# A change to a kernel

A Trainium2 kernel in raw Bass. Each change is traced through the code before it is run; then its result is given, and at the end why.

## The inputs

From the reference program:

~~~python
D_MODEL = 1024
BATCH = 1
SEQ = 512
DEPTH = 2
GRID_W = 64
CTX_LEN = 256
EPS = 1e-6
ROPE_BASE = 10000.0
Q_BLOCK = 128
NEG_INF = -1e30
A_HEADS = 4
A_NOPE = 128
A_ROPE = 64
A_V = 128
A_Q_RANK = 256
A_KV_RANK = 128
B_HEADS = 8
B_KV_HEADS = 2
B_HD = 64
WINDOW = 128
C_HEADS = 4
C_DK = 64
C_DV = 128
C_DECAY_RANK = 16
C_DECAY_TEMP = 16.0
C_CHUNK = 64
D_HEADS = 4
D_KV_HEADS = 2
D_HD = 128
N_BRANCH = 4
BRANCH_W = 512
D_FF = 4 * D_MODEL
A_COLS = A_Q_RANK + A_KV_RANK + A_ROPE
B_COLS = (B_HEADS + 2 * B_KV_HEADS) * B_HD
C_COLS = 2 * C_HEADS * C_DK + 2 * C_HEADS * C_DV + 2 * C_DECAY_RANK
D_COLS = (D_HEADS + 2 * D_KV_HEADS) * D_HD
GATE_COLS = N_BRANCH * D_MODEL
IN_SPLITS = (A_COLS, B_COLS, C_COLS, D_COLS, GATE_COLS)
IN_COLS = A_COLS + B_COLS + C_COLS + D_COLS + GATE_COLS
kernel_name = 'hybrid_parallel_mixer_flow_block'
_drawn_inputs = setup_inputs
def setup_inputs(seed: int = 0) -> dict:
    key = jax.random.key(seed)
    ks = jax.random.split(key, 24)
    f32 = jnp.float32
    L, D = DEPTH, D_MODEL
    def nrm(k, shape, scale):
        return jax.random.normal(k, shape, f32) * scale
    def gain(k, shape):
        return 1.0 + 0.05 * jax.random.normal(k, shape, f32)
    return {
        'x': nrm(ks[0], (BATCH, SEQ, D), 1.0),
        'c': nrm(ks[1], (BATCH, D), 1.0),
        'ctx': nrm(ks[2], (BATCH, CTX_LEN, D), 1.0),
        'c_ctx': nrm(ks[3], (D,), 1.0),
        'ada_w': nrm(ks[4], (L, D, 6 * D), 0.5 * D ** -0.5),
        'ada_b': nrm(ks[5], (L, 6 * D), 0.01),
        'norm1_w': gain(ks[6], (L, D)),
        'norm2_w': gain(ks[7], (L, D)),
        'w_in': nrm(ks[8], (L, D, IN_COLS), D ** -0.5),
        'mla_q_norm_w': gain(ks[9], (L, A_Q_RANK)),
        'mla_w_uq': nrm(ks[10], (L, A_Q_RANK, A_HEADS * (A_NOPE + A_ROPE)), A_Q_RANK ** -0.5),
        'mla_kv_norm_w': gain(ks[11], (L, A_KV_RANK)),
        'mla_w_ukv': nrm(ks[12], (L, A_KV_RANK, A_HEADS * (A_NOPE + A_V)), A_KV_RANK ** -0.5),
        'swa_sink': nrm(ks[13], (L, B_HEADS), 1.0),
        'gla_w_decay': nrm(ks[14], (L, 2, C_DECAY_RANK, C_HEADS * C_DK), C_DECAY_RANK ** -0.5),
        'gla_b_decay': nrm(ks[15], (L, 2, C_HEADS * C_DK), 0.01),
        'gla_norm_w': gain(ks[16], (L, C_DV)),
        'gqa_q_norm_w': gain(ks[17], (L, D_HD)),
        'gqa_k_norm_w': gain(ks[18], (L, D_HD)),
        'w_branch': nrm(ks[19], (L, N_BRANCH, BRANCH_W, D), BRANCH_W ** -0.5),
        'w_o': nrm(ks[20], (L, D, D), D ** -0.5),
        'mlp_w1': nrm(ks[21], (L, D, D_FF), D ** -0.5),
        'mlp_w2': nrm(ks[22], (L, D_FF, D), D_FF ** -0.5),
        'final_norm_w': gain(ks[23], (D,)),
    }
def setup_inputs(seed=0):
    import zlib
    import numpy as np
    out = dict(_drawn_inputs(seed))
    spreads = {}
    factors = {'norm1_w': 3.5,
     'mla_q_norm_w': 8.0,
     'mla_kv_norm_w': 8.0,
     'swa_sink': 64.0,
     'gla_b_decay': 8.0,
     'gla_norm_w': 7.152,
     'gqa_q_norm_w': 8.0,
     'gqa_k_norm_w': 8.0}
    for name, (base, spread) in spreads.items():
        noise = np.random.default_rng([zlib.crc32(name.encode()), seed]).standard_normal(out[name].shape)
        drawn = base * np.exp(spread * noise) if base else spread * noise
        out[name] = __import__('jax').numpy.asarray(drawn.astype(out[name].dtype))
    for name, factor in factors.items():
        out[name] = (out[name] * factor).astype(out[name].dtype)
    return out
~~~

## The kernel

This version passes the check below. Parts that the changes do not touch are left out, as marked.

~~~python
import numpy as np
import concourse.bass as bass
from concourse import mybir
from contextlib import ExitStack, contextmanager
P = 128
D_MODEL, SEQ, CTX, DEPTH, GRID_W = 1024, 512, 256, 2, 64
T = SEQ + CTX
KT = D_MODEL // P
NB, LB = T // P, SEQ // P
EPS, ROPE_BASE, NEG_INF = 1e-6, 10000.0, -1e30
A_HEADS, A_NOPE, A_ROPE, A_V, A_Q_RANK, A_KV_RANK = 4, 128, 64, 128, 256, 128
B_HEADS, B_KV, B_HD, WINDOW = 8, 2, 64, 128
B_GROUP = B_HEADS // B_KV
C_HEADS, C_DK, C_DV, C_RANK, C_TEMP = 4, 64, 128, 16, 16.0
# ... lines 15 to 20 left out
B0 = A0 + A_Q_RANK + A_KV_RANK + A_ROPE
# ... lines 22 to 29 left out
BRANCH_INDEX = {"A": 0, "B": 1, "C": 2, "D": 3}
ADA_TILES = 6 * D_MODEL // P
ADA_FIRST = 2 * KT
ADA_PER_GROUP = ADA_TILES // (D_FF // D_MODEL)
N_GATE = N_BRANCH * KT
MOD_SHIFT1, MOD_SCALE1, MOD_GATE1, MOD_SHIFT2, MOD_SCALE2, MOD_GATE2 = (KT * n for n in range(6))
# ... lines 36 to 42 stand in the diff
N_PROJ = {b: len(PROJ[b]) for b in BRANCHES}
LEVEL_GATES, WHOLE_GATES = 12, (1, 2)
LATER_GATES = ({"C": LEVEL_GATES + 5 * WHOLE_GATES[0], "A": 3, "B": 8, "D": 4},
               {"C": LEVEL_GATES + 5 * WHOLE_GATES[1], "A": 2, "B": 5, "D": 3})
FIRST_GATE = [{b: sum(n_gates[a] for a in BRANCHES[:n]) for n, b in enumerate(BRANCHES)} for n_gates in LATER_GATES]
COL, N_COLS = {}, 0
for _name, _n in (("ada_b", ADA_TILES), ("norm1", KT), ("norm2", KT), ("final", KT), ("a_q", 2), ("a_kv", 1),
                  ("c_norm", 1), ("d_q", 1), ("d_k", 1), ("c_bias", C_HEADS), ("sink", B_HEADS)):
# ... lines 51 to 53 left out
    def __init__(self, sem, unit=1, half=False, credit=0):
        self.sem, self.unit, self.half, self.credit = sem, unit, half, credit
# ... lines 56 to 60 left out
    def next(self, sig, n=1):
        if self.turn is None:
            self.taken[sig] = self.taken.get(sig, 0) + n
            return self.taken[sig] * sig.unit + sig.credit
        self.body[sig] = self.body.get(sig, 0) + n
        first = (self.taken.get(sig, 0) + self.body[sig]) * sig.unit + sig.credit
        return self.turn * (self.per_turn(sig) * sig.unit) + first
# ... lines 68 to 90 left out
    def next(self, slot, sig):
        free = self.last(slot)
        self.declared[sig] = self.declared.get(sig, 0) + 1
        self.held[slot] = (sig.sem, self.declared[sig] + sig.credit)
        return free
    def job_before_last(self, counts, x, sig):
        before = self.declared.get(sig, 0) + sig.credit - 1 + x
# ... lines 98 to 102 left out
def build(nc, w_ada, w8, w_gate, w_merge, xT, cvec, cols_d, small_d, wdec_d, tabs_d, const_d, glamask_d, winmask_d, out):
# ... lines 104 to 106 left out
    with ctx:
        ROW, N_ROWS = T * 4, 53
# ... lines 109 to 112 left out
        def at(name, shape, dt, offset):
            return nc.alloc_sbuf_tensor_at(name, [P] + shape, dt, offset=arena_at + offset)
        def rows(name, first, n, dt=f32):
            return at(name, [n, T], dt, first * ROW)
        R_X, R_H, R_M, R_Y, R_S = 0, KT, 3 * KT, 4 * KT, 5 * KT
        X = rows("X", R_X, KT)
# ... lines 119 to 124 left out
        XS = rows("XS", R_X, KT)
        SS = rows("SS", R_S, N_ROWS - R_S)
# ... lines 127 to 129 left out
        V = rows("V", R_X, 4)
# ... lines 131 to 140 left out
        for k in range(2):
            raw.append(at(f"raw{k}", [KT, P], f32, offset + k * KT * P * 4))
            wh.append(at(f"wh{k}", [KT, P], f32r, offset + (2 + 2 * k) * KT * P * 4))
            wl.append(at(f"wl{k}", [KT, P], f32r, offset + (3 + 2 * k) * KT * P * 4))
        offset += 6 * KT * P * 4
        ada_g_raw = [at(f"ada_g_raw{k}", [KT, P], f32, offset + k * D_MODEL * 4) for k in range(2)]
        offset += 2 * D_MODEL * 4
        mod_g_t = [at(f"mod_g_t{k}", [P], f32, offset + k * P * 4) for k in range(2)]
        offset += 2 * P * 4
        logits_out = at("logits_out", [T], f32, offset)
        offset += T * 4
# ... lines 152 to 158 stand in the diff
            return t
        ident_all, ones = const("ident", [P + 2]), const("ones", [P])
        ident, sel = ident_all[:, 0:P], ident_all[:, P:P + 2]
        cs_wide = const("cs_wide", [KT, 32])
        tab = const("tab", [2 * SEQ + P])
        glamask = const("glamask", [len(LEVELS), P])
        winmask = const("winmask", [2, P])
# ... lines 166 to 168 left out
        cv, cs = const("cv", [KT * 2]), const("cs", [KT * 2])
        epsc = const("epsc", [1])
        negmax, sums, sink_e = const("negmax", [4]), const("sums", [4]), const("sink_e", [4])
# ... lines 172 to 177 stand in the diff
        level_at = [slot[2][:, 0:SEQ], slot[2][:, SEQ:2 * SEQ]]
        level_ctx_at = [slot[3][:, 0:CTX], slot[3][:, CTX:2 * CTX]]
        later = slot[3][:, SEQ:2 * SEQ]
# ... lines 181 to 184 left out
        def sig(name, **kw):
            return Signal(ctx.enter_context(nc.semaphore(name)), **kw)
        raw_full = [sig(f"raw_full{k}", unit=16, half=True) for k in range(2)]
        ada_full = [sig(f"ada_full{k}", unit=16, half=True) for k in range(2)]
# ... lines 189 to 194 stand in the diff
        job_done = sig("job_done")
        logits_copied, logits_saved = sig("logits_copied"), sig("logits_saved", unit=16)
        logits_back = [sig(f"logits_back{k}", unit=16) for k in range(2)]
# ... lines 198 to 210 left out
        copied, r_read, tr_done = sig("copied"), sig("r_read"), sig("tr_done")
        normed, rot_done, rot_read, roped = sig("normed"), sig("rot_done"), sig("rot_read"), sig("roped")
# ... lines 213 to 228 left out
            return ((0, SEQ), (SEQ, T)) if n == T else ((0, SEQ),)
        def sides(n):
            return ((0, SEQ, 0), (SEQ, T, 1)) if n == T else ((0, SEQ, 0),)
# ... lines 232 to 237 stand in the diff
            tiles = []
            nq = queries(layer) // P
            if branch == "B":
                for g in range(B_KV):
                    for n in range(nq):
                        keys = [m for m in (n - 1, n, n + 1) if 0 <= m < LB] if n < LB else []
                        for j in range(B_GROUP):
                            tiles.append(dict(last=j == B_GROUP - 1, first=j == 0, g=g, j=j, n=n, keys=keys + list(range(LB, NB)),
                                              lat=len(keys), col=j * P, width=B_GROUP * P))
# ... lines 247 to 256 left out
            return C_HEADS if branch == "C" else sum(t["last"] for t in attention_tiles(branch, layer))
        def score_span(branch, tile):
            if branch == "B":
                return SEQ - tile["lat"] * P, T
            return (0, T) if len(tile["keys"]) == NB else (SEQ, T)
        def key_units(tile):
            n = len(tile["keys"])
# ... lines 264 to 282 left out
        EARLY = next(n for n, (kind, j) in enumerate(PROJ["C"]) if kind == "v")
        EARLY_COPIES = sum(kind != "r" for kind, _ in PROJ["C"][:EARLY])
        def decay_slot(h):
            return slot[0 if h else 1]
        LAG = 3
        EXP_AND_LN = "natural_log_exp_and_others"
        SCALE = {"A": (A_NOPE + A_ROPE) ** -0.5, "B": B_HD ** -0.5, "D": D_HD ** -0.5}
# ... lines 290 to 299 stand in the diff
        acc, qi, ki, kit = SS[:, 7, :], SS[:, 8, :], SS[:, 9, :], SS[:, 10, :]
        state = at("state", [NB, P], f32, (R_S + 11) * ROW)
        def level_buffer(n):
            return (n + 1) % 2
        QR, KN = XS[:, 3:5, :], [XS[:, 5, :], XS[:, 6, :], XS[:, 7, :], SS[:, 8, :]]
# ... lines 305 to 314 stand in the diff
        def output_parts(branch, tile, dst):
            if branch == "B":
                g, n = tile["g"], tile["n"]
                src = values_at[0:B_HD, 0:tile["width"]].rearrange("p (a o s) -> p o a s", o=2, s=P)
                return [(dst[odd * B_HD:(odd + 1) * B_HD, 2 * g:2 * g + 2, n * P:(n + 1) * P], src[:, odd, :, :]) for odd in range(2)]
            return [(dst[:, tile["h"], tile["q0"]:tile["q0"] + tile["width"]], values_at[:, 0:tile["width"]])]
# ... lines 321 to 328 left out
        def _(sp):
            def tile(src, dst, full, p, size):
                sp.dma_start(dst[p][:, 0:size, :], src).then_inc(full[p].sem, 16)
            for dst, src in ((cv[:, :], cvec), (cols[:, :, :], cols_d), (ident_all[:, :], const_d)):
                sp.dma_start(dst, src).then_inc(consts_in.sem, 16)
# ... lines 334 to 336 left out
            for c in range(FIRST_PIECES):
                for a in range(2):
                    src = w_ada[a * KT + 2 * c:a * KT + 2 * c + 2].rearrange("t p k n -> p t k n")
                    sp.dma_start(ada_first[c][:, 2 * a:2 * a + 2, :, :], src).then_inc(ada_first_full[c].sem, 16)
# ... lines 341 to 400 left out
        def _(pool):
# ... lines 402 to 407 left out
            def tables(b, layer):
                if b == "C":
                    pool.dma_start(tab[64:64 + 2 * C_RANK, 0:C_HEADS * P], wdec_d[layer]).then_inc(tab_in.sem, 16)
                else:
                    pool.dma_start(tab[:, :], tabs_d[1 if b == "D" else 0]).then_inc(tab_in.sem, 16)
                if b == "A":
                    pool.dma_start(w_small[:, :], small_d[layer]).then_inc(small_in.sem, 16)
            for layer in range(DEPTH):
                nq = queries(layer)
                if layer == 0:
                    for dst, src in ((glamask[:, :, :], glamask_d), (winmask[:, :, :], winmask_d)):
                        pool.dma_start(dst, src).then_inc(masks_in.sem, 16)
# ... lines 420 to 424 left out
                for b, after in zip(BRANCHES, BRANCHES[1:] + "M"):
                    if b == "C":
                        pool.wait_ge(copied.sem, w.next(copied, COPIES["C"] + (OTHER_COPIES if layer else 0)))
# ... lines 428 to 447 left out
        def _(pe):
# ... lines 449 to 451 left out
            def mm(dst, lhsT, rhs, start=True, stop=True):
                return pe.matmul(dst, lhsT, rhs, start=start, stop=stop)
# ... lines 454 to 473 left out
            def first_modulation(c):
                pe.wait_ge(*slots.next(2 + c // 2, mod_t_ready))
                pe.wait_ge(ada_first_full[c].sem, w.next(ada_first_full[c], 2))
                dst = slot[2 + c // 2][:, (c % 2) * SEQ:(c % 2 + 1) * SEQ].rearrange("p (a s) -> p a s", s=P)
# ... lines 478 to 481 left out
            def first_columns(c):
                pe.wait_ge(*slots.next(c // 2, mod_read))
                pe.wait_ge(mod_t_ready.sem, w.next(mod_t_ready))
                for t in range(4):
                    at = (c % 2) * SEQ + 2 * t
# ... lines 487 to 518 left out
            def ones_sum(where, src, n, release, first=True, last=True):
                if first:
                    pe.wait_ge(*slots.next(where, release))
                for lo, hi in chunks(n):
                    ins = mm(slot[where][:, lo:hi], ones[:, :], src[:, lo:hi], start=first, stop=last)
# ... lines 524 to 530 left out
            def later_gate(layer, g, part, first_k, end_k):
# ... lines 532 to 545 left out
                dst, lo, hi = (later[:, 0:SEQ], 0, SEQ) if part == 0 else (later[:, 0:CTX], SEQ, T)
# ... lines 547 to 604 left out
            def project(branch, nq):
                plan = PROJ[branch]
                for n in range(len(plan) + 1):
# ... lines 608 to 631 left out
                        ones_sum(beside, SQ["D"][(n - 1) % 2], nq if kind == "q" else T, ln_read).then_inc(sum_done.sem, 1)
                    elif branch == "A":
                        pe.wait_ge(squared.sem, w.next(squared))
                        if kind == "cq":
                            ones_sum(1, SQ["A"][j], nq, ln_read, j == 0, j == 1).then_inc(sum_done.sem, 1)
                        else:
                            ones_sum(3, SQ["A"][0], T, ln_read).then_inc(sum_done.sem, 1)
# ... lines 639 to 641 left out
            def branch_c(layer, nq):
                nc_q = nq // P
                pe.wait_ge(copied.sem, w.next(copied, COPIES["C"] - EARLY_COPIES))
                chain_begins()
                steps = later_steps("C", layer, C_HEADS * (len(LEVELS) + 1))
# ... lines 647 to 660 left out
                for h in range(C_HEADS):
# ... lines 662 to 665 left out
                    transposes("c0", slot[0], ki, NB, kt_copied).then_inc(kt_done.sem, 1)
# ... lines 667 to 707 left out
            def branch_a(nq):
# ... lines 709 to 714 left out
                for n, (kind, h) in enumerate(order):
                    where = 2 * (n % 2)
                    pe.wait_ge(*slots.next(f"c{where}", copied))
# ... lines 718 to 724 left out
                for h in range(A_HEADS):
                    where = 2 * (h % 2)
                    pe.wait_ge(*slots.next(f"c{where}", copied))
# ... lines 728 to 730 left out
                for n in range(NB):
                    where = 2 * (n % 2)
                    pe.wait_ge(*slots.next(f"c{where}", copied))
                    mm(slot[where][:, 0:A_HEADS * A_V], XS[:, 2, n * P:(n + 1) * P],
                       w_ukv[:, A_HEADS:2 * A_HEADS, :]).then_inc(proj_done.sem, 1)
                pe.wait_ge(copied.sem, w.next(copied, COPIES["A"]))
                for j in range(2):
                    chain_rotate(j, QR[:, j, :])
                pe.wait_ge(roped.sem, w.next(roped, 4))
                chain_over(("c0", "c2", ("rotated", 0), ("rotated", 1)))
            def attention(branch, layer):
# ... lines 742 to 746 left out
                for i in range(len(tiles) + LAG + 1):
                    if i < len(tiles):
                        tile = tiles[i]
                        out_s = slot[i % 2]
                        pe.wait_ge(*slots.next(f"c{i % 2}", exp_ready))
                        a, b = score_span(branch, tile)
                        n = tile["n"]
# ... lines 754 to 768 stand in the diff
                                if hi <= a:
                                    continue
                                if branch == "A":
                                    part = slice((h % 2) * A_ROPE, (h % 2 + 1) * A_ROPE)
                                    mm(out_s[:, lo:hi], QY[:, h, qs_], KN[h][:, lo:hi], start=True, stop=False)
                                    last = mm(out_s[:, lo:hi], QR[part, h // 2, qs_], KR[part, lo:hi], start=False, stop=True)
                                else:
                                    last = mm(out_s[:, lo:hi], QY[:, h, qs_], KD[:, h // (D_HEADS // D_KV), lo:hi])
# ... lines 777 to 779 left out
                    if i > LAG and tiles[i - LAG - 1]["last"]:
# ... lines 781 to 784 left out
                        for x, m in enumerate(tile["keys"]):
                            pt = PT[branch][:, x, 0:tile["width"]]
                            flags = dict(start=x == 0, stop=x == len(tile["keys"]) - 1)
# ... lines 788 to 848 left out
            for layer in range(DEPTH):
# ... lines 850 to 855 left out
                for b in BRANCHES:
                    if b in "BD":
                        pe.wait_ge(tab_in.sem, w.next(tab_in))
                    project(b, nq)
                    if b == "C":
# ... lines 861 to 868 stand in the diff
                    if b != "C":
                        attention(b, layer)
                    merge(b, layer, nq, outputs(b, layer))
# ... lines 872 to 876 left out
        def _(act):
# ... lines 878 to 880 left out
            def done(ins):
                ins.then_inc(act_own.sem, 1)
                act.wait_ge(act_own.sem, w.next(act_own))
            def high(n, p):
                act.wait_ge(raw_full[p].sem, w.next(raw_full[p]))
                size = SIZES[jobs[0] // N_JOBS][n]
                act.activation(wh[p][:, 0:size, :], raw[p][:, 0:size, :], ACT.Copy).then_inc(high_done.sem, 1)
# ... lines 888 to 901 left out
            def rsqrt(src, n, dim, rstd, sums_to_take=1):
                act.wait_ge(sum_done.sem, w.next(sum_done, sums_to_take))
                act.activation(rstd[:, 0:n], src[:, 0:n], ACT.Ln, scale=1.0 / dim, bias=epsc[:, 0:1]).then_inc(ln_read.sem, 1)
# ... lines 905 to 909 left out
            def later_out(layer, part):
# ... lines 911 to 917 left out
                dst, src = (logits_out[:, 0:SEQ], later[:, 0:SEQ]) if part == 0 else (logits_out[:, SEQ:T], later[:, 0:CTX])
                act.activation(dst, src, ACT.Copy).then_inc(logits_copied.sem, 1)
# ... lines 920 to 923 left out
            def later_ada_out(bank):
                g = kept[0]
                act.activation(mod_g_t[g % 2][:, :], bank[:, CTX:CTX + P], ACT.Copy).then_inc(ada_g_copied.sem, 1)
                if g > 0:
                    act.activation(mod[:, ADA_FIRST + g - 1, :], bank[:, CTX + P:CTX + P + 2], ACT.Copy).then_inc(column_read.sem, 1)
            def whole_out(layer, i, more):
# ... lines 930 to 933 left out
                act.activation(logits_out[:, 0:SEQ], level_at[i], ACT.Copy).then_inc(logits_copied.sem, 1)
                if layer == 0:
                    act.activation(logits_out[:, SEQ:T], beside[:, 0:CTX], ACT.Copy).then_inc(logits_copied.sem, 1)
# ... lines 937 to 943 left out
            def norm(n, gain, shift_at, first=False):
# ... lines 945 to 951 left out
                for k in range(KT):
# ... lines 953 to 960 left out
                    act.activation(Hh[:, k, 0:n], tmp[:, k % 2, 0:n], ACT.Copy).then_inc(h_high.sem, 1)
# ... lines 962 to 966 left out
            def project(branch, layer, nq):
                plan = PROJ[branch]
                def copy_out(n, kind, j, s):
                    nn = nq if kind in ("r", "q", "cq") else T
                    if kind == "r":
                        act.activation(QY[:, j, 0:nn], s[:, 0:nn], ACT.Sigmoid).then_inc(sil_ready.sem, 1)
                    elif kind == "misc":
                        act.activation(misc, s[:, 0:T], ACT.Copy).then_inc(copied.sem, 1)
                    elif branch == "C" and kind in "qk":
                        dst, scale = (qq, C_DK ** -0.5) if kind == "q" else (kk, 1.0)
                        for half in range(2):
                            for copy in range(2):
                                ins = act.activation(dst[copy * C_DK:(copy + 1) * C_DK, 2 * j + half, 0:nn],
                                                     s[half * C_DK:(half + 1) * C_DK, 0:nn], ACT.Copy, scale=scale)
                        ins.then_inc(copied.sem, 1)
                    elif kind == "v":
                        act.activation(VT[branch][j % 2], s[:, 0:T], ACT.Copy).then_inc(copied.sem, 1)
                    elif branch == "A":
                        if n == 2:
                            act.wait_ge(sum_done.sem, w.next(sum_done))
# ... lines 987 to 996 stand in the diff
                    if n < len(plan):
                        if plan[n][0] == "misc":
                            act.preload_act_table_set(EXP_AND_LN)
                        p = begin_job()
                        copy_out(n, plan[n][0], plan[n][1], slot[2 * p])
                    if branch == "C" and n == EARLY:
# ... lines 1003 to 1008 stand in the diff
                        act.wait_ge(tr_done.sem, w.next(tr_done))
                        dst = VB[:, :, :].rearrange("p a t -> p (a t)") if branch == "B" else V[:, j, :]
                        act.activation(dst, slot[beside][:, 0:T], ACT.Copy).then_inc(copied.sem, 1)
                    elif branch == "D":
# ... lines 1013 to 1018 stand in the diff
                if branch == "D":
                    act.wait_ge(normed.sem, w.next(normed, 2))
            def branch_c(layer, nq):
                f, b = slice(0, C_DK), slice(C_DK, P)
                hooks = len(LEVELS) + 1
                ends = later_ends("C", layer, C_HEADS * hooks)
# ... lines 1025 to 1033 left out
                def output_high(h):
                    act.wait_ge(y_full.sem, w.next(y_full))
                    act.activation(Yh[:, h, 0:nq], QY[:, h, 0:nq], ACT.Copy).then_inc(y_high.sem, 1)
# ... lines 1037 to 1040 left out
                for h in range(C_HEADS):
# ... lines 1042 to 1055 left out
                    for n, m in enumerate(LEVELS):
# ... lines 1057 to 1067 left out
                        if n == 0:
                            act.wait_ge(kt_done.sem, w.next(kt_done))
                            act.activation(kit, slot[0][:, 0:T], ACT.Copy).then_inc(kt_copied.sem, 1)
                        if n == 1:
                            act.wait_ge(lvl_done.sem, w.next(lvl_done))
                            ins = act.activation(acc[:, 0:SEQ], level_at[0], ACT.Copy)
                            if nq == T:
                                ins = act.activation(acc[:, SEQ:T], level_ctx_at[0], ACT.Copy)
                            ins.then_inc(acc_first.sem, 1)
# ... lines 1077 to 1086 left out
            def branch_a(nq):
                order = [("n", h) for h in range(A_HEADS)] + [("rope", j) for j in range(2)]
                for n, (kind, h) in enumerate(order):
                    act.wait_ge(proj_done.sem, w.next(proj_done))
                    act.activation(QY[:, h, 0:nq] if kind == "n" else QR[:, h, 0:nq], slot[2 * (n % 2)][:, 0:nq], ACT.Copy).then_inc(copied.sem, 1)
                act.wait_ge(normed.sem, w.next(normed, 3))
                for h in range(A_HEADS):
                    act.wait_ge(proj_done.sem, w.next(proj_done))
                    act.activation(KN[h], slot[2 * (h % 2)][:, 0:T], ACT.Copy).then_inc(copied.sem, 1)
                va = VA[:, :, :].rearrange("p a t -> p (a t)")
                for n in range(NB):
                    act.wait_ge(proj_done.sem, w.next(proj_done))
                    act.activation(va[:, n * SEQ:(n + 1) * SEQ], slot[2 * (n % 2)][:, 0:SEQ], ACT.Copy).then_inc(copied.sem, 1)
            def attention(branch, layer):
# ... lines 1101 to 1104 left out
                for i in range(len(tiles) + LAG + 2):
                    if i - 1 > LAG and tiles[i - LAG - 2]["last"]:
                        act.wait_ge(o_done.sem, w.next(o_done))
                        for hi_, ps in output_parts(branch, tiles[i - LAG - 2], Yh):
                            ins = act.activation(hi_, ps, ACT.Copy)
                        ins.then_inc(y_high.sem, 1)
                    if LAG < i <= len(tiles) + LAG:
                        tile = tiles[i - LAG - 1]
                        for lo, hi in key_units(tile):
                            act.wait_ge(prob_t.sem, w.next(prob_t))
                            act.activation(PT[branch][:, lo:hi, tile["col"]:tile["col"] + P],
                                           unit_bank(units)[:, 0:(hi - lo) * P].rearrange("p (b s) -> p b s", s=P), ACT.Copy).then_inc(pt_ready.sem, 1)
# ... lines 1117 to 1215 left out
        def _(dve):
# ... lines 1217 to 1257 left out
            def low_part(k, n):
                dve.wait_ge(h_high.sem, w.next(h_high))
                dve.tensor_tensor(Hl[:, k, 0:n], tmp[:, k % 2, 0:n], Hh[:, k, 0:n].bitcast(f32), ALU.subtract).then_inc(h_ready.sem, 1)
# ... lines 1261 to 1277 left out
            def first_norm(layer):
# ... lines 1279 to 1281 left out
                for c in range(FIRST_PIECES):
                    dve.wait_ge(ada_read.sem, w.next(ada_read, 4))
                    src = slot[2 + c // 2][:, (c % 2) * SEQ:(c % 2 + 1) * SEQ]
                    dve.tensor_copy(mod_t[:, c * SEQ:(c + 1) * SEQ], src).then_inc(mod_t_ready.sem, 1)
# ... lines 1286 to 1304 left out
            def rope(row, rotated_at, t, parts=P, src=None):
                src = row if src is None else src
# ... lines 1307 to 1311 left out
                dve.tensor_tensor(row[r, 0:SEQ], row[r, 0:SEQ], t[r, 0:SEQ], ALU.add).then_inc(roped.sem, 1)
            def decay_sums(layer, h):
# ... lines 1314 to 1321 left out
                for c in range(NB):
                    ins = dve.tensor_tensor_scan(cx[:, c, 1:P], ones[:, 0:P - 1], lc[:, c, 0:P - 1], 0.0, ALU.mult, ALU.add)
# ... lines 1324 to 1328 left out
                dve.tensor_tensor(diff[0].rearrange("p (b s) -> p b s", s=P), totb, cumy.rearrange("p (b s) -> p b s", s=P),
                                  ALU.subtract).then_inc(diff_ready.sem, 1)
            def project(branch, layer, nq):
                plan = PROJ[branch]
                for n in range(len(plan) + 1):
# ... lines 1334 to 1341 left out
                    if n > 0 and branch == "D" and plan[n - 1][0] in "qk":
                        kind, j = plan[n - 1]
                        nn = nq if kind == "q" else T
                        row = QY[:, j, 0:nn] if kind == "q" else KD[:, j, 0:nn]
                        dve.wait_ge(rstd_ready.sem, w.next(rstd_ready))
                        dve.scalar_tensor_tensor(out=row, in0=row, scalar=col(layer, "d_" + kind), in1=RSTD["D"][(n - 1) % 2][:, 0:nn],
                                                 op0=ALU.mult, op1=ALU.mult).then_inc(normed.sem, 1)
                    back = 2 if branch == "D" else 1
# ... lines 1350 to 1355 stand in the diff
                dve.wait_ge(r_read.sem, w.next(r_read, 4))
                hooks = len(LEVELS) + 1
                ends = later_ends("C", layer, C_HEADS * hooks)
# ... lines 1359 to 1378 left out
                def output_low(h):
                    dve.wait_ge(y_full.sem, w.next(y_full))
                    dve.wait_ge(y_high.sem, w.next(y_high))
                    dve.tensor_tensor(Yl[:, h, 0:nq], QY[:, h, 0:nq], Yh[:, h, 0:nq].bitcast(f32), ALU.subtract).then_inc(y_low.sem, 1)
                for h in range(C_HEADS):
                    if h > 0:
                        decay_sums(layer, h)
                    def difference(n):
# ... lines 1387 to 1389 left out
                        dve.tensor_tensor(diff[level_buffer(n)][:, 0:nq].rearrange("p (b s) -> p b s", s=2 * m),
                                          cumy[:, 0:nq].rearrange("p (b s) -> p b s", s=2 * m), mid, ALU.subtract).then_inc(diff_ready.sem, 1)
                    def overlay(n):
# ... lines 1393 to 1399 left out
                        ins = dve.copy_predicated(acc[:, 0:SEQ].rearrange("p (b s) -> p b s", s=P), mask.to_broadcast([P, LB, P]),
                                                  level_at[n % 2].rearrange("p (b s) -> p b s", s=P))
                        if nq == T:
                            ins = dve.copy_predicated(acc[:, SEQ:T].rearrange("p (b s) -> p b s", s=P), mask.to_broadcast([P, NB - LB, P]),
                                                      level_ctx_at[n % 2].rearrange("p (b s) -> p b s", s=P))
                        ins.then_inc(lvl_read.sem, 1)
# ... lines 1406 to 1419 left out
                    def state_step(step):
                        for part, order in orders:
                            src, dst = order[step], order[step + 1]
                            if step == 0:
                                ins = dve.tensor_copy(state[part, dst, :], ds[part, src, :])
                            else:
                                ins = dve.scalar_tensor_tensor(out=state[part, dst, :], in0=state[part, src, :], scalar=dec[part, src:src + 1],
# ... lines 1427 to 1485 left out
            def attention(branch, layer):
# ... lines 1487 to 1489 left out
                for i in range(len(tiles) + LAG + 2):
# ... lines 1491 to 1493 left out
                    if i < len(tiles):
# ... lines 1495 to 1499 left out
                        if branch == "B":
                            head = tile["g"] * B_GROUP + tile["j"]
                            ins = dve.tensor_scalar(negmax[:, s:s + 1], rowmax[:, s:s + 1], -SCALE[branch], nsink[:, head:head + 1], ALU.mult, ALU.min)
                        else:
                            ins = dve.tensor_scalar(negmax[:, s:s + 1], rowmax[:, s:s + 1], -SCALE[branch], None, ALU.mult)
# ... lines 1505 to 1517 left out
                    if i - 1 > LAG and tiles[i - LAG - 2]["last"]:
                        dve.wait_ge(y_high.sem, w.next(y_high))
                        for (lo_, ps), (hi_, _) in zip(output_parts(branch, tiles[i - LAG - 2], Yl), output_parts(branch, tiles[i - LAG - 2], Yh)):
                            ins = dve.tensor_tensor(lo_, ps, hi_.bitcast(f32), ALU.subtract)
# ... lines 1522 to 1590 left out
            def add_to_x(k, where, gate_at, n):
                for lo, hi, side in sides(n):
                    ins = dve.scalar_tensor_tensor(out=X[:, k, lo:hi], in0=slot[where][:, lo:hi], scalar=mod[:, gate_at + k, side:side + 1],
# ... lines 1594 to 1606 left out
            for layer in range(DEPTH):
# ... lines 1608 to 1620 left out
                if layer == 0:
                    dve.wait_ge(masks_in.sem, w.next(masks_in, 2))
# ... lines 1623 to 1635 left out
                for k in range(KT):
                    dve.wait_ge(m_high.sem, w.next(m_high))
                    dve.tensor_tensor(Ml[:, k, 0:nq], M[:, k, 0:nq], Mh[:, k, 0:nq].bitcast(f32), ALU.subtract).then_inc(m_low.sem, 1)
# ... lines 1639 to 1649 left out
def tiles_of(w, cols):
    k = w.shape[0]
    return np.ascontiguousarray(w[:, cols].reshape(k // P, P, len(cols) // P, P).transpose(2, 1, 0, 3))
# ... lines 1653 to 1667 left out
def kernel(x, c, ctx, c_ctx, ada_w, ada_b, norm1_w, norm2_w, w_in, mla_q_norm_w, mla_w_uq, mla_kv_norm_w, mla_w_ukv,
# ... lines 1669 to 1678 left out
    span = lambda start, n: np.arange(start, start + n)
    ada, w8, w_gate, w_merge, cols, small, wdec = [], [], [], [], [], [], []
    for l in range(DEPTH):
        ada.append(tiles_of(ada_w[l], span(0, 6 * D_MODEL)))
        zero = np.zeros((D_MODEL, P - A_ROPE - 2 * C_RANK), np.float32)
        misc = np.concatenate([w_in[l][:, span(A0 + A_Q_RANK + A_KV_RANK, A_ROPE)], w_in[l][:, span(C_LR, 2 * C_RANK)], zero], 1)
        w8 += [tiles_of(w_in[l], span(C_R, 512)), tiles_of(misc, span(0, P)), tiles_of(w_in[l], span(C_Q, 256)),
# ... lines 1686 to 1693 stand in the diff
            w8.append(tiles_of(mlp_w1[l], span(g * D_MODEL, D_MODEL)))
            w8.append(tiles_of(mlp_w2[l][g * D_MODEL:(g + 1) * D_MODEL], span(0, D_MODEL)))
        for b in BRANCHES:
            i = BRANCH_INDEX[b]
            w_gate.append(tiles_of(w_in[l], span(G0 + i * D_MODEL, D_MODEL)))
            w_merge.append(tiles_of(w_branch[l, i], span(0, D_MODEL)))
        per = lambda a: a.reshape(-1, P).T
        decay_bias = np.stack([np.concatenate([gla_b_decay[l, d, h * C_DK:(h + 1) * C_DK] for d in range(2)]) for h in range(C_HEADS)], 1)
        cols.append(np.concatenate([per(ada_b[l]), per(norm1_w[l]), per(norm2_w[l]), per(final_norm_w), per(mla_q_norm_w[l]),
# ... lines 1703 to 1733 left out
~~~

## The check

Each version is built for the chip and then run in the instruction-level simulator with its race detector on. The run must end, and the outputs must be finite and agree with the reference within bounds. A version can fail by a data race, a semaphore race, a deadlock, NaN or inf, wrong values, a read of memory that it has not written, or a refusal by the build. The simulator fills memory that was never written with NaN and refuses most reads of bytes that still belong to an earlier tile.

## Change 1, to the kernel above

~~~diff
--- before.py
+++ after.py
@@ -36,7 +36,7 @@
 PROJ = {
     "C": [("r", h) for h in range(4)] + [("misc", 0), ("q", 0), ("q", 1), ("k", 0), ("k", 1)] + [("v", h) for h in range(4)],
     "A": [("cq", 0), ("cq", 1), ("ckv", 0)],
-    "B": [("q", j) for j in range(4)] + [("k", 0), ("v", 0)],
+    "B": [("k", 0)] + [("q", j) for j in range(4)] + [("v", 0)],
     "D": [("q", j) for j in range(4)] + [("k", 0), ("k", 1), ("v", 0), ("v", 1)],
 }
 FIRST_PIECES = KT // 2
@@ -152,7 +152,9 @@
         ada_raw = ada_g_raw
         logits_in = [SS[:, 8 + k, :] for k in range(2)]
         cursor = [offset]
+        const_at = {}
         def const(name, shape):
+            const_at[name] = cursor[0]
             t = at(name, shape, f32, cursor[0])
             cursor[0] += (4 * int(np.prod(shape)) + 31) // 32 * 32
             assert cursor[0] <= arena_bytes
@@ -172,6 +174,8 @@
         rowmax, recip = const("rowmax", [4]), const("recip", [4])
         tot, dec = const("tot", [NB]), const("dec", [NB])
         nsink = const("nsink", [B_HEADS])
+        tab_offset = const_at["tab"]
+        ident_r, winmask_r = at("ident_r", [P], f32r, tab_offset), at("winmask_r", [2, P], f32r, tab_offset + P * 4)
         cos_t, sin_t, rot_t = tab[:, 0:SEQ], tab[:, SEQ:2 * SEQ], tab[:, 2 * SEQ:2 * SEQ + P]
         slot = [ctx.enter_context(nc.psum_tensor(f"slot{k}", [P, 1024], f32)) for k in range(4)]
         unit_at, values_at = [slot[2][:, 0:SEQ], slot[2][:, SEQ:2 * SEQ]], slot[3][:, 0:SEQ]
@@ -189,6 +193,7 @@
         ada_first_full = [sig(f"ada_first_full{c}", unit=16) for c in range(FIRST_PIECES)]
         x_first = [sig(f"x_first{k}", unit=16) for k in range(2)]
         masks_in = sig("masks_in", unit=16)
+        split_high, split_low, masks_split = sig("split_high"), sig("split_low"), sig("masks_split")
         ada_g_full = [sig(f"ada_g_full{k}", unit=16) for k in range(2)]
         ada_read = sig("ada_read")
         high_done, low_done = sig("high_done"), sig("low_done")
@@ -232,6 +237,7 @@
         def col(layer, name, k=0):
             return cols[:, layer, COL[name] + k:COL[name] + k + 1]
         COPIES = {b: sum({"r": 0, "v": 2}.get(kind, 1) for kind, _ in PROJ[b]) for b in BRANCHES}
+        B_SPLITS = sum(kind != "v" for kind, _ in PROJ["B"])
         COPIES["A"] += A_HEADS + A_HEADS // 2 + A_HEADS + NB
         OTHER_COPIES = sum(COPIES[b] for b in BRANCHES[1:])
         def attention_tiles(branch, layer):
@@ -290,10 +296,13 @@
         PB = {"A": [XS[:, k, :] for k in range(3)] + [SS[:, 9, :]], "B": [SS[:, 3 + k, :] for k in range(4)], "D": [SS[:, 3 + k, :] for k in range(4)]}
         PT = {"A": at("PT_A", [NB, SEQ], f32, (R_S + 4) * ROW), "B": at("PT_B", [NB, SEQ], f32, (R_S + 7) * ROW)}
         PT["D"] = PT["B"]
-        QB, KB = XS[:, 1:5, :], XS[:, 0, :]
+        QS = rows("QS", R_X, B_HEADS, f32r)
+        KS = [rows(f"KS{k}", R_S + k, 1, f32r) for k in range(3)] + [rows("KS3", R_S + 12, 1, f32r)]
+        K_HIGH, K_LOW = [KS[0][:, 0, :], KS[1][:, 0, :]], [KS[2][:, 0, :], KS[3][:, 0, :]]
+        QT = [SS[:, 3 + k, :] for k in range(3)]
         KD = at("KD", [2, T], f32, (R_X + 4) * ROW)
-        VT = {"C": [XS[:, 4, :], XS[:, 5, :]], "B": [XS[:, 6, :], XS[:, 6, :]], "D": [XS[:, 6, :], XS[:, 7, :]]}
-        VB = at("VB", [NB, P], f32, (R_X + 5) * ROW)
+        VT = {"C": [XS[:, 4, :], XS[:, 5, :]], "B": [SS[:, 6, :], SS[:, 6, :]], "D": [XS[:, 6, :], XS[:, 7, :]]}
+        VB = at("VB", [NB, P], f32, (R_S + 11) * ROW)
         la, cumx, cumy = SS[:, 0, :], SS[:, 1, :], SS[:, 2, :]
         diff, ee = [SS[:, 3, :], XS[:, 4, :]], [SS[:, 4, :], XS[:, 5, :]]
         ks, qs = [SS[:, 5, :], XS[:, 6, :]], [SS[:, 6, :], XS[:, 7, :]]
@@ -305,10 +314,10 @@
         KR = SS[:, 11, :]
         SQ = {"A": [SS[:, 9, :], SS[:, 10, :]], "D": [SS[:, 0, :], SS[:, 1, :]]}
         RSTD = {"A": [XS[:, 5, :], XS[:, 6, :]], "D": [SS[:, 2, :], SS[:, 3, :]]}
-        ROT = {"A": SS[:, 10, :], "B": SS[:, 11, :], "D": SS[:, 11, :]}
+        ROT = {"A": SS[:, 10, :], "B": SS[:, 7, :], "D": SS[:, 11, :]}
         def rotated(branch, kind, j):
             if branch == "B":
-                return QB[:, j, :] if kind == "q" else KB
+                return QT[(1 + j if kind == "q" else 0) % 3]
             return QY[:, j, :] if kind == "q" else KD[:, j, :]
         def flat1(ap):
             return ap.rearrange("p (a t) -> p a t", a=1)
@@ -754,15 +763,18 @@
                         qs_ = slice(n * P, (n + 1) * P)
                         if branch == "B":
                             g, j = tile["g"], tile["j"]
-                            part = slice(g * B_HD, (g + 1) * B_HD)
-                            q = QB[part, j, qs_]
-                            for x, m in enumerate(tile["keys"][:tile["lat"]]):
-                                dst = out_s[:, a + x * P:a + (x + 1) * P]
-                                edge = m != n
-                                mm(dst, q, KB[part, m * P:(m + 1) * P], start=True, stop=not edge)
-                                if edge:
-                                    mm(dst, ident[:, :], winmask[:, 0 if m < n else 1, :], start=False, stop=True)
-                            last = mm(out_s[:, SEQ:T], q, KB[part, SEQ:T])
+                            q = QS[:, 2 * j + g, qs_]
+                            near = tile["keys"][:tile["lat"]]
+                            edges = [m for m in near if m != n]
+                            if near:
+                                keys = slice(near[0] * P, (near[-1] + 1) * P)
+                                mm(out_s[:, a:SEQ], q, K_HIGH[g][:, keys], start=True, stop=False)
+                                mm(out_s[:, a:SEQ], q, K_LOW[g][:, keys], start=False, stop=False)
+                            for m in edges:
+                                dst = out_s[:, a + (m - near[0]) * P:a + (m - near[0] + 1) * P]
+                                mm(dst, ident_r[:, :], winmask_r[:, 0 if m < n else 1, :], start=False, stop=m == edges[-1])
+                            mm(out_s[:, SEQ:T], q, K_HIGH[g][:, SEQ:T], start=True, stop=False)
+                            last = mm(out_s[:, SEQ:T], q, K_LOW[g][:, SEQ:T], start=False, stop=True)
                         else:
                             h = tile["h"]
                             for lo, hi in ((0, SEQ), (SEQ, T)):
@@ -861,8 +873,9 @@
                         branch_c(layer, nq)
                     if b == "A":
                         branch_a(nq)
-                    if b == "B" and layer == 0:
-                        pe.wait_ge(masks_in.sem, w.next(masks_in, 2))
+                    if b == "B":
+                        pe.wait_ge(split_low.sem, w.next(split_low, B_SPLITS))
+                        pe.wait_ge(masks_split.sem, w.next(masks_split))
                     if b in "BD":
                         pe.wait_ge(copied.sem, w.next(copied, COPIES[b]))
                         pe.wait_ge(roped.sem, w.next(roped, sum(kind != "v" for kind, _ in PROJ[b])))
@@ -987,10 +1000,23 @@
                         act.activation(SQ["A"][n % 2][:, 0:nn], s[:, 0:nn], ACT.Square).then_inc(squared.sem, 1)
                         act.activation(XS[:, n, 0:nn], s[:, 0:nn], ACT.Copy).then_inc(copied.sem, 1)
                     elif branch == "B":
-                        act.activation(QB[:, j, 0:nn] if kind == "q" else KB[:, 0:nn], s[:, 0:nn], ACT.Copy).then_inc(copied.sem, 1)
+                        if n >= 3:
+                            act.wait_ge(split_low.sem, w.next(split_low))
+                        act.activation(rotated("B", kind, j)[:, 0:nn], s[:, 0:nn], ACT.Copy).then_inc(copied.sem, 1)
                     else:
                         act.activation(SQ["D"][n % 2][:, 0:nn], s[:, 0:nn], ACT.Square).then_inc(squared.sem, 1)
                         act.activation(QY[:, j, 0:nn] if kind == "q" else KD[:, j, 0:nn], s[:, 0:nn], ACT.Copy).then_inc(copied.sem, 1)
+                def split_into_high(kind, j):
+                    act.wait_ge(roped.sem, w.next(roped))
+                    src = rotated("B", kind, j)
+                    for g in range(B_KV):
+                        part = slice(g * B_HD, (g + 1) * B_HD)
+                        if kind == "q":
+                            ins = act.activation(QS[part, 2 * j + g, 0:nq], src[part, 0:nq], ACT.Copy)
+                        else:
+                            for copy in range(2):
+                                ins = act.activation(K_HIGH[g][copy * B_HD:(copy + 1) * B_HD, 0:T], src[part, 0:T], ACT.Copy)
+                    ins.then_inc(split_high.sem, 1)
                 if branch == "C":
                     act.preload_act_table(ACT.Sigmoid)
                 for n in range(len(plan) + 1):
@@ -1003,6 +1029,8 @@
                         decays(layer, 0)
                     if n == 0:
                         continue
+                    if branch == "B" and n >= 2 and plan[n - 2][0] in "qk":
+                        split_into_high(*plan[n - 2])
                     kind, j = plan[n - 1]
                     beside = 1 + 2 * ((n - 1) % 2)
                     if kind == "v":
@@ -1013,6 +1041,12 @@
                         if n > 2:
                             act.wait_ge(normed.sem, w.next(normed))
                         rsqrt(slot[beside], nq if kind == "q" else T, D_HD, RSTD["D"][(n - 1) % 2])
+                if branch == "B":
+                    if layer == 0:
+                        act.wait_ge(masks_in.sem, w.next(masks_in, 2))
+                    act.activation(ident_r[:, :], ident, ACT.Copy)
+                    act.activation(winmask_r[:, :, :], winmask[:, :, :], ACT.Copy).then_inc(masks_split.sem, 1)
+                    act.wait_ge(split_low.sem, w.next(split_low, B_SPLITS - 2))
                 if branch == "A":
                     rsqrt(slot[1], nq, A_Q_RANK, RSTD["A"][0], 1)
                     rsqrt(slot[3], T, A_KV_RANK, RSTD["A"][1], 1)
@@ -1350,6 +1384,21 @@
                     if branch in "BD" and n >= back and plan[n - back][0] in "qk":
                         rope(rotated(branch, *plan[n - back]), slot[1 + 2 * ((n - back) % 2)], ROT[branch])
                         dve.wait_ge(roped.sem, w.next(roped))
+                    if branch == "B" and n >= 2 and plan[n - 2][0] in "qk":
+                        split_into_low(nq, *plan[n - 2])
+            def split_into_low(nq, kind, j):
+                dve.wait_ge(split_high.sem, w.next(split_high))
+                src = rotated("B", kind, j)
+                for g in range(B_KV):
+                    part, other = slice(g * B_HD, (g + 1) * B_HD), slice((1 - g) * B_HD, (2 - g) * B_HD)
+                    if kind == "q":
+                        high = QS[part, 2 * j + g, 0:nq].bitcast(f32)
+                        ins = dve.tensor_tensor(QS[other, 2 * j + g, 0:nq], src[part, 0:nq], high, ALU.subtract)
+                    else:
+                        high = K_HIGH[g][part, 0:T].bitcast(f32)
+                        for copy in range(2):
+                            ins = dve.tensor_tensor(K_LOW[g][copy * B_HD:(copy + 1) * B_HD, 0:T], src[part, 0:T], high, ALU.subtract)
+                ins.then_inc(split_low.sem, 1)
             def branch_c(layer, nq):
                 f, b = slice(0, C_DK), slice(C_DK, P)
                 dve.wait_ge(copied.sem, w.next(copied, COPIES["C"] + (OTHER_COPIES if layer else 0)))
@@ -1686,8 +1735,9 @@
                tiles_of(w_in[l], span(C_K, 256)), tiles_of(w_in[l], span(C_V, 512))]
         w8.append(tiles_of(w_in[l], span(A0, A_Q_RANK + A_KV_RANK)))
         heads = [g * B_GROUP + j for j in range(B_GROUP) for g in range(B_KV)]
+        w8.append(tiles_of(w_in[l], span(B0 + B_HEADS * B_HD, B_KV * B_HD)))
         w8.append(tiles_of(w_in[l], np.concatenate([span(B0 + h * B_HD, B_HD) for h in heads])))
-        w8.append(tiles_of(w_in[l], span(B0 + B_HEADS * B_HD, 2 * B_KV * B_HD)))
+        w8.append(tiles_of(w_in[l], span(B0 + (B_HEADS + B_KV) * B_HD, B_KV * B_HD)))
         w8.append(tiles_of(w_in[l], span(D0, (D_HEADS + 2 * D_KV) * D_HD)))
         w8.append(tiles_of(w_o[l], span(0, D_MODEL)))
         for g in range(FF_GROUPS):
~~~

### Trace

1. The hunks, in order.
- `PROJ["B"]` becomes k, q0..q3, v.
- `const_at` records offsets. `ident_r` and `winmask_r` (f32r) are laid over `tab`.
- New signals are `split_high`, `split_low` and `masks_split`. `B_SPLITS` is added.
- `QS` takes rows 0..7, `KS` takes SS 0, 1, 2, 12, `QT` takes SS 3..5, `VT["B"]` SS 6, `VB` SS 11, `ROT["B"]` SS 7.
- `rotated("B", ...)` returns one of three `QT` rows.
- PE scores use the split operands. PE waits for `split_low` and `masks_split`.
- ACT gains `split_into_high`, the mask copies and a final `split_low` wait.
- DVE gains `split_into_low`.
- The host packs k, q, v weights in that order.

2. Does the weight order match? `w8` now gets k (128 columns from B0+512), q (512 columns in `heads` order), then v (128 columns from B0+640). The plan has 1+4+1 tiles in the same order. The total stays six tiles.

3. Space. `rows("KS3", R_S + 12, 1)` is row 52 of `N_ROWS` = 53. `QS` covers rows 0..7, just the X scratch. `PT["B"]` at R_S+7 has 6*512*4 = 12288 bytes, four rows of 3072 bytes, so SS 7..10. `VB` on SS 11 and `KS3` on SS 12 stay clear of it. `PB["B"]` on SS 3..6 overlaps `QT` and `VT`, to be checked for order. No arena growth occurs.

4. Does the arithmetic of the score hold? For head (j, g), `QS` holds q high on half g and q low on the other half. `K_HIGH[g]` and `K_LOW[g]` hold k high and k low on both halves. The two matmuls sum (qh+ql)·kh + (qh+ql)·kl, which is the product wanted. `heads` puts g on the partition half, as `part` does.

5. PSUM ranges. For n=0, `near`=[0,1], a=256, the write is 256:512, and the edge m=1 lands at 384:512. For n=2, `near`=[1,2,3], a=128, edges land at 128:256 and 384:512. For n=4, `near` is empty and only 512:768 is written. Each `start=True` is in its own bank (columns 0..511 against 512..1023), and no second start meets an open group. The centre block never gets `stop=True`; the Trainium skill's PSUM page says that flag has no observable effect on hardware. On hardware this closes.

6. Are the ACT and DVE operands legal? `src[part]` and `high` in the subtraction start in the same quadrant, so the two-input quadrant hazard of the vector-engine page is not met. Cross-half outputs start at 0 or 64, like the C copies. The matmul operands are all f32r and are written under f32r names by ACT or DVE.

7. `QT` reuse. k goes to QT[0], q0 to QT[1], q1 to QT[2], q2 to QT[0], q3 to QT[1]. ACT at n=3 waits `split_low` 1, which is k's low part. At n=4 it waits 2, q0's low part. The tail waits for `B_SPLITS - 2` = 3 more, total 5. DVE increments once for each of n=2..6, five in all. So `PB["B"]` cannot overwrite `QT` before its last low read.

8. Is there a cycle? DVE n=2 waits for `split_high` 1, issued by ACT at n=2 after job 2 is copied out. ACT's high part of k needs DVE's rope from DVE n=1, which comes earlier. The last pair is plan[4], roped at DVE n=5 and split at n=6. The printed lines show no cycle; the inside of `begin_job` and the low-weight step are left out.

9. Masks. ACT waits `masks_in` for 2 DMAs, value 32, in layer 0, and increments `masks_split` once a layer. PE waits once a layer. The counts agree.

10. `ident_r` covers `tab` columns 0..127 and `winmask_r` 128..383, all inside `cos_t`. `rot_t` starts at column 1024 and is clear. Do the copies come after the last rope of B has read `cos_t`? The only ordering with DVE is through `act.wait_ge(roped.sem, w.next(roped))` inside `split_into_high`, since the final `split_low` wait comes after the copies. PE must also finish the masks before D's table DMA rewrites `tab[:, :]`; the Pool waits are left out, so that half stays open.

11. Which value does that ACT wait use? `next` gives `self.taken.get(sig, 0) + n`, counted for what that counter has taken. `roped` has one increment at each rope's end, `...ALU.add).then_inc(roped.sem, 1)`. PE takes 4 in `branch_a`, then `sum(kind != "v" ...)` = 5 for B and 6 for D. Engines that skip increments add them by hand: Pool takes `COPIES["C"] + (OTHER_COPIES if layer else 0)`.

12. Does ACT take A's 4 somewhere? ACT's `project` has no `roped` take for A or D. ACT's `branch_a` is printed whole and takes only `proj_done` and `normed`. `split_into_high` is the sole printed ACT use. ACT's attention preamble and its merge part have omitted lines, which cannot be judged.

13. With no earlier take, branch order C, A, B, D gives layer 0 these numbers. After A, `roped` is 4. For B, k's rope raises it to 5 and q0's to 6. ACT's five waits ask for 1, 2, 3, 4, 5. The first four are met before B ropes anything, and the fifth is met by k's rope.

14. Follow k. ACT copies k to QT[0] at n=0. At n=2 it asks `roped` >= 1, already true, then reads `src[part, 0:T]` for `K_HIGH`. DVE's rope at its n=1 writes `row[r, 0:SEQ]` of that same QT[0] after waiting for PE's rotation. ACT's own job waits cover PE's projections, not DVE's rope. Nothing printed orders this read after the write.

15. The same for the masks: ACT's last take is 5, while q3's rope raises `roped` to 9. The copy into `cos_t` columns 0..383 can run beside that rope's reading of `cos_t`. In layer 1 the shortfall grows by D's 6 plus A's 4.

16. Ranking. The short `roped` count on ACT puts an unordered read of `QT` beside DVE's rope in the first B projection, before any B score. The `tab` overlay is a second unordered access of the same sort. Wrong values could follow from either, but a race detector meets the access pair first. The forecast is a data race, with doubt left only by ACT lines that are omitted.

Verdict before the run: it fails with a data race (chance of passing: 32 in 100).

### Result

The version failed with a data race.

~~~text
RaceCondition: Single-core race (core 0)
READ(SS_61) without proper synchronization with prior op WRITE(SS_61) which is DVE instruction #514, but this READ is only synchronized with DVE instructions through #511.
Prior Instruction I-21651 : DVE TensorTensor wait:S[rot_read]>=4 out=[dt.float32@SS_61_set+2304:[[9984, 128], [1, 512]]] in=[dt.float32@SS_61_set+2304:[[9984, 128], [1, 512]], dt.float32@SS_61_set+5376:[[9984, 128], [1, 512]]] op=AluOpType.add  update:S[roped]++1
Current Instruction I-17625 : ACT Activation wait:S[roped]>=1 out=[dt.float32r@KS0_111_set:[[768, 64], [1, 768]]] in=[dt.float32@SS_61_set+2304:[[9984, 64], [1, 768]], 0, 1, 0] func=ActivationFunctionType.Copy 
~~~

## Trying a fix

Steps 11 to 14 found it: `split_into_high` takes one `roped` per row from a count that omits branch A's four. Hence `S[roped]>=1` on the read of `SS_61`, beside DVE #514, k's rope. Layer 1 also lacks D's six. The repair must skip ten there and four in layer 0.

~~~diff
--- before.py
+++ after.py
@@ -1007,4 +1007,6 @@
                         act.activation(SQ["D"][n % 2][:, 0:nn], s[:, 0:nn], ACT.Square).then_inc(squared.sem, 1)
                         act.activation(QY[:, j, 0:nn] if kind == "q" else KD[:, j, 0:nn], s[:, 0:nn], ACT.Copy).then_inc(copied.sem, 1)
+                if branch == "B":
+                    w.next(roped, 4 + (sum(kind != "v" for kind, _ in PROJ["D"]) if layer else 0))
                 def split_into_high(kind, j):
                     act.wait_ge(roped.sem, w.next(roped))
~~~

ACT then asks for 5 to 9 in layer 0 and 20 to 24 in layer 1, so each split follows its own rope and the mask copies follow q3's rope. No cycle appears, since DVE ropes a row one iteration before its split. The doubt is in the left-out Pool waits: D's table DMA may reach `tab` while PE still reads `ident_r` and `winmask_r`. Chance of passing: 50 in 100.

The patched version passed the check.

The run confirms that taking A's and D's `roped` increments on ACT removes the race; the patched version was not run on a chip. The patch cures the fault. It adds no instruction, only corrects the five waits, and gives up no part of the change. The forecast's doubt over D's table DMA guessed at left-out Pool lines; the run reported no fault there. The literal 4 must follow A's `roped` increments if their count changes.

## Why change 1 failed

The rule comes from the code. `next` adds `n` to `self.taken[sig]` and returns that total times `sig.unit` plus `sig.credit`, so an engine waits for the right total only if it also takes the increments that it does not otherwise need.

Before the change ACT read no roped row of B: it wrote `QB` and `KB`, and PE, which takes every branch's `roped` increments, read them.

A chip would be at risk too: the Trainium skill's architecture overview calls unsynced concurrent access to the same memory a real hazard, and ACT could split a half-rotated k. Not run.

The trace in hindsight. Steps 11 to 14 decided it, and they hold. Step 12 rested partly on left-out ACT lines; the wait value in the message settles that nothing had been taken before. Step 15's second access pair, the mask copies over `cos_t` beside q3's rope, was not named by the message, and no run tested it alone. The patched version closes it, since ACT's last split waits for 9 in layer 0, q3's own rope. Step 8 left `begin_job` unseen and step 10 left the Pool waits unseen; the passing run shows no fault there in the simulator.

To carry over. When an engine starts waiting on a semaphore that earlier phases also increment, compare its first wait value with the total reached before the phase, in each layer; with cumulative counters, skipped increments must be taken by hand.
